# A change to a kernel

A Trainium2 kernel in Tile. Each change is traced through the code before it is run; then its result is given, and at the end why.

## The inputs

From the reference program:

~~~python
D_MODEL = 1024
BATCH = 1
SEQ = 1024
DEPTH = 2
DEC_BATCH = 8
DEC_SEQ = 16
PAST_LEN = 128
CHUNK = 64
EPS = 1e-6
A_WIDTH = 256
A_GROUPS = 4
A_GDIM = A_WIDTH // A_GROUPS
A_CHUNK = 128
B_WIDTH = 256
B_KW = 31
C_HEADS = 8
C_NOPE = 64
C_ROPE = 32
C_VDIM = 64
C_QRANK = 256
C_KVRANK = 128
C_WIDTH = C_HEADS * C_VDIM
ROPE_THETA = 10000.0
Q_BLOCK = 128
MEM_LEN = 256
MEM_HEADS = 4
MEM_HDIM = 128
MEM_WIDTH = MEM_HEADS * MEM_HDIM
D_FF = 4 * D_MODEL
IN_WIDTH = 2 * A_WIDTH + 2 * B_WIDTH + C_QRANK + C_KVRANK + C_ROPE
MIX_WIDTH = A_WIDTH + B_WIDTH + C_WIDTH
kernel_name = 'hybrid_streaming_encoder_step'
~~~

The reference program's inputs, by name, type and shape:

~~~text
x_prompt: float32 [1, 1024, 1024]
x_sample: float32 [8, 16, 1024]
mem_prompt: float32 [1, 256, 1024]
cache_mla_latent: float32 [2, 8, 128, 128]
cache_mla_krope: float32 [2, 8, 128, 32]
cache_conv: float32 [2, 8, 30, 256]
cache_mem_k: float32 [2, 8, 256, 4, 128]
cache_mem_v: float32 [2, 8, 256, 4, 128]
norm_mix_g: float32 [2, 1024]
w_in: float32 [2, 1024, 1440]
a_norm_g: float32 [2, 256]
a_ws: float32 [2, 4, 128, 128]
a_bs: float32 [2, 4, 128]
b_dw_w: float32 [2, 31, 256]
b_dw_b: float32 [2, 256]
b_ln_g: float32 [2, 256]
b_ln_b: float32 [2, 256]
c_qa_g: float32 [2, 256]
c_w_uq: float32 [2, 256, 768]
c_kva_g: float32 [2, 128]
c_w_ukv: float32 [2, 128, 1024]
c_qn_g: float32 [2, 64]
c_qr_g: float32 [2, 32]
c_kn_g: float32 [2, 64]
c_kr_g: float32 [2, 32]
w_out: float32 [2, 1024, 1024]
norm_mem_g: float32 [2, 1024]
mem_norm_g: float32 [2, 1024]
w_mq: float32 [2, 1024, 512]
w_mk: float32 [2, 1024, 512]
w_mv: float32 [2, 1024, 512]
w_mo: float32 [2, 512, 1024]
m_q_g: float32 [2, 128]
m_k_g: float32 [2, 128]
norm_ffn_g: float32 [2, 1024]
w_ff1: float32 [2, 1024, 4096]
w_ff2: float32 [2, 4096, 1024]
~~~

## The kernel

This version passes the check below. Parts that the changes do not touch are left out, as marked.

~~~python
import bisect
import heapq
import math
from contextlib import contextmanager
import numpy as np
import concourse.bass as bass
import concourse.tile as tile
from concourse import bacc, mybir
from concourse.bass_utils import run_bass_kernel_spmd
F32 = mybir.dt.float32
F32R = mybir.dt.float32r
AF = mybir.ActivationFunctionType
ALU = mybir.AluOpType
AX = mybir.AxisListType
EPS = 1e-6
NEG = -1e30
L = 2
D = 1024
T = 1152
CW = 384
NCH = 3
N_G, N_S = 6, 1
GROUPS = 3
CO = (2, 0, 1)
NT = 9
NPR = 4
DFF = 4096
NB = DFF // 256
W_F = 21000
W_R = 36048
KEEP = 6144
BIAS = 400.0
RAW_F = 4096
W_RAW = 2048
W_T = 1664
C_NMIX, C_NMEM, C_NFFN, C_MEMN, C_LNG, C_QG, C_KG = 0, 8, 16, 24, 32, 34, 35
C_QA, C_TAP, C_CB, C_LNB, C_MQG = 36, 38, 100, 102, 104
NCOL = 105
B_AN, B_KVA, B_QR, B_QRS, B_KR, B_KRS, B_MK = 0, 256, 384, 416, 448, 480, 512
B_BS = 640
NBC = 896
K_ID, K_M1024, K_M256, K_NH, K_NE, K_EPS, K_SM, K_CM = 0, 128, 256, 384, 400, 406, 407, 431
NK = 433
K_TRIL, K_COS, K_SIN = 433, 561, 849
# ... lines 45 to 51 left out
    half = 16
# ... lines 53 to 71 left out
class Buf:
    def __init__(self, arena, lo, n):
        self.arena, self.lo, self.n = arena, lo, n
        self.ap = arena.ap[:, lo:lo + n]
    def v(self, *dims):
        names = "abcdef"[:len(dims)]
        n = 1
        for d in dims:
            n *= d
        return self.ap[:, 0:n].rearrange("p (" + " ".join(names) + ") -> p " + " ".join(names), **dict(zip(names, dims)))
    def free(self):
        self.arena.release(self)
class Halves:
    def __init__(self, bh, bl):
        self.bufs, self.h, self.l, self.done = (bh, bl), bh.ap, bl.ap, 0.0
    def free(self):
        for b in self.bufs:
            b.free()
class Rows:
    def __init__(self, bufs, n):
        self.bufs, self.n = bufs, n
    def h(self, k, s=slice(None)):
        return self.bufs[k].ap[:, 0:self.n][:, s]
    def l(self, k, s=slice(None)):
        return self.bufs[k].ap[:, self.n:2 * self.n][:, s]
    def free(self):
        for b in self.bufs:
            b.free()
class Arena:
    def __init__(self, enc, ap, lo, hi, name):
        self.enc, self.ap, self.name = enc, ap, name
        self.segs = [(lo, hi, 0.0)]
        self.used, self.peak = 0, 0
    def find(self, n, end=0):
        now = self.enc.now()
        best = None
        i, segs = 0, self.segs
        while i < len(segs):
            j = i
            while j + 1 < len(segs) and segs[j + 1][0] == segs[j][1]:
                j += 1
            lo, hi = segs[i][0], segs[j][1]
            if hi - lo >= n:
                starts = {lo, hi - n}
                for s in segs[i:j + 1]:
                    if s[0] + n <= hi:
                        starts.add(s[0])
                    if s[1] - n >= lo:
                        starts.add(s[1] - n)
                for a in sorted(starts):
                    t = max(s[2] for s in segs[i:j + 1] if s[0] < a + n and s[1] > a)
                    left = min(a - lo, hi - a - n)
                    key = (-a,) if end > 0 else (a,) if end < 0 else (max(t - now, 0.0), left > 0, hi - lo, left, a)
                    if best is None or key < best[0]:
                        best = (key, a, t)
            i = j + 1
        return best
    def fits(self, n):
        run, end = 0, None
        for a, b, _ in self.segs:
            run = run + (b - a) if a == end else b - a
            end = b
            if run >= n:
                return True
        return False
    def left(self):
        return sum(b - a for a, b, _ in self.segs)
    def alloc(self, n, end=0):
        best = self.find(n, end)
        if best is None:
            raise MemoryError(f"{self.name}: {n} words wanted, used {self.used}, free {self.segs}")
        _, lo, t = best
        out = []
        for a, b, s in self.segs:
            if a < lo:
                out.append((a, min(b, lo), s))
            if b > lo + n:
                out.append((max(a, lo + n), b, s))
        self.segs = sorted(x for x in set(out) if x[1] > x[0])
        self.used += n
        self.peak = max(self.peak, self.used)
        b = Buf(self, lo, n)
        b.t = t
        self.enc.after(t)
        return b
    def release(self, buf):
        self.used -= buf.n
        self.segs = sorted(self.segs + [(buf.lo, buf.lo + buf.n, self.enc.last())])
class Thread:
    def __init__(self, gen, prio, tc, seq, name):
        self.gen, self.prio, self.tc, self.pe, self.seq, self.name, self.cond = gen, prio, tc, 0.0, seq, name, None
SPECIAL = {AF.Exp: "L", AF.Ln: "L", AF.Gelu: "G", AF.Tanh: "G"}
SETS = {"L": "natural_log_exp_and_others", "G": "gelu_and_others"}
class Enc:
    def __init__(self, tc, io, psg, pss, arena_f, arena_r, dram):
        self.tc, self.nc, self.io = tc, tc.nc, io
        self.psg, self.pss = psg, pss
        self.e = {"PE": 0.0, "DMA": 0.0}
        self.busy = {"ACT": [], "DVE": [], "POOL": []}
        self.threads, self.events, self.seq = [], {}, 0
        self.cur = Thread(None, 0, 0.0, 0, "start")
        self.gfree, self.sfree = [0.0] * N_G, [0.0] * N_S
        self.F = Arena(self, arena_f, 0, W_F, "F")
        self.AR = Arena(self, arena_r, 0, W_R, "R")
        self.table, self.table_ins, self.table_ops = None, None, []
        self.yscr, self.xscr, self.kvscr = dram
    def now(self):
        return max(self.e["PE"], self.cur.tc)
    def last(self):
        return max(self.cur.tc, self.cur.pe)
    def after(self, t):
        self.cur.tc = max(self.cur.tc, t)
    def gap(self, eng, t, cost):
        b = self.busy[eng]
        i = bisect.bisect_right(b, (t, math.inf))
        if i and b[i - 1][1] > t:
            t = b[i - 1][1]
        while i < len(b) and b[i][0] < t + cost:
            t = max(t, b[i][1])
            i += 1
        return t, i
    def op(self, eng, cost, lat=90.0):
        th = self.cur
        if eng == "PE":
            fin = max(self.e["PE"], th.tc) + cost
            self.e["PE"] = fin
            th.pe = fin + 170.0
        elif eng == "DMA":
            fin = max(self.e[eng], th.tc, th.pe) + cost
            self.e[eng] = fin
            th.tc = fin + lat
        else:
            t, i = self.gap(eng, max(th.tc, th.pe), cost)
            b = self.busy[eng]
            b.insert(i, (t, t + cost))
            if len(b) > 400:
                del b[:200]
            th.tc = t + cost + lat
    @contextmanager
    def fork(self):
        th = self.cur
        tc, pe = th.tc, th.pe
        yield
        th.side = max(th.tc, th.pe)
        th.tc, th.pe = tc, pe
    def spawn(self, gen, prio, name, tc=None):
        self.seq += 1
        t = Thread(gen, prio, self.last() if tc is None else tc, self.seq, name)
        self.threads.append(t)
        return t
    def plan(self):
        while self.threads:
            run = [t for t in self.threads if t.cond is None or t.cond()]
            if not run:
                raise RuntimeError("stuck: " + ", ".join(t.name for t in self.threads)
                                   + f" F {self.F.used} {self.F.segs} R {self.AR.used} {self.AR.segs}")
            now = self.e["PE"]
            ready = [t for t in run if t.tc <= now]
            th = min(ready, key=lambda t: (t.prio, t.seq)) if ready else min(run, key=lambda t: (t.tc, t.prio, t.seq))
            self.cur, th.cond = th, None
            try:
                th.cond = next(th.gen)
            except StopIteration:
                self.threads.remove(th)
    def set(self, *name, t=None):
        self.events[name] = self.last() if t is None else t
    def wait(self, *name):
        while name not in self.events:
            yield lambda: name in self.events
        if self.events[name] > self.cur.tc:
            self.after(self.events[name])
            yield
    def A(self, arena, n, end=0, keep=None):
        ok = lambda: arena.fits(n) and (keep is None or arena.left() - n >= keep())
        while not ok():
            yield ok
        b = arena.alloc(n, end)
        if b.t > self.e["PE"]:
            yield
        return b
    def rows(self, arena, k):
        bs = []
        for _ in range(k):
            b = yield from self.A(arena, 2 * CW, 1)
            bs.append(b)
        return Rows(bs, CW)
    def pair(self, n, end=0, keep=None):
        bh = yield from self.A(self.AR, n, end, None if keep is None else lambda: keep() + n)
        bl = yield from self.A(self.AR, n, end)
        return Halves(bh, bl)
    def _slot(self, free):
        if self.cur.tc > self.e["PE"]:
            yield
        while not free:
            yield lambda: bool(free)
        t = heapq.heappop(free)
        if t > self.cur.tc:
            self.after(t)
            yield
    def G(self):
        yield from self._slot(self.gfree)
        return self.psg.tile([128, 512], F32, name="g", tag="g")
    def S(self):
        yield from self._slot(self.sfree)
        return self.pss.tile([128, 1024], F32, name="s", tag="s")
    def RG(self):
        heapq.heappush(self.gfree, self.last())
    def RS(self):
        heapq.heappush(self.sfree, self.last())
    @staticmethod
    def n(ap):
        n = 1
        for d in ap.shape[1:]:
            n *= d
        return n
    @staticmethod
    def psum(ap):
        return ap.tensor.space == bass.MemoryType.PSUM if hasattr(ap.tensor, "space") else False
    def act(self, out, in_, func, bias=None, scale=None, accum_out=None):
        kw = {}
        c = self.n(in_) / 1.2 + 90.0
        for k, x in (("bias", bias), ("scale", scale)):
            if x is not None:
                kw[k] = x
                c += 0.0 if isinstance(x, float) else 60.0
        if accum_out is not None:
            kw["accum_out"] = accum_out
            c += 93.0
        kind = SPECIAL.get(func)
        if kind and kind != self.table:
            p = self.nc.scalar.preload_act_table_set(SETS[kind])
            for o in self.table_ops + ([self.table_ins] if self.table_ins else []):
                self._order(p, o)
            self.table, self.table_ins, self.table_ops = kind, p, []
            self.op("ACT", 1300.0)
        i = self.nc.scalar.activation(out, in_, func, **kw)
        if kind:
            self._order(i, self.table_ins)
            self.table_ops.append(i)
        self.op("ACT", c)
    def _order(self, a, b):
        self.tc.add_manual_dep(
            a.ins, b.ins.name,
            mybir.DependencyInfo(mybir.DependencyClass.NoSync, mybir.DependencyReason.DATA),
            reason="table order")
    def acopy(self, out, in_):
        self.nc.scalar.copy(out, in_)
        self.op("ACT", self.n(out) / 1.2 + 90.0)
    def vtt(self, out, a, b, op):
        self.nc.vector.tensor_tensor(out=out, in0=a, in1=b, op=op)
        self.op("DVE", self.n(out) / 0.96 + 66.0)
    def ptt(self, out, a, b, op):
        self.nc.gpsimd.tensor_tensor(out=out, in0=a, in1=b, op=op)
        n = self.n(out)
        self.op("POOL", n * 2.1 + 147.0 if op != ALU.pow else n * 165.0 + 298.0)
    def pick(self, cd, cp, bias=0.0):
        t = max(self.cur.tc, self.cur.pe)
        return self.gap("DVE", t, cd)[0] + cd + bias <= self.gap("POOL", t, cp)[0] + cp
    def tt(self, out, a, b, op, bias=0.0):
        n = self.n(out)
        (self.vtt if self.pick(n / 0.96 + 66, n * 2.1 + 147, bias) else self.ptt)(out, a, b, op)
    def scl(self, x, s):
        n = self.n(x)
        t = max(self.cur.tc, self.cur.pe)
        e = lambda eng, c: self.gap(eng, t, c)[0] + c
        ends = (e("ACT", n / 1.2 + 152), e("DVE", n / 1.92 + 130) + BIAS, e("POOL", n * 1.15 + 130) + 100)
        if ends[0] == min(ends):
            self.act(x, x, AF.Copy, scale=s)
        elif ends[1] == min(ends):
            self.vts(x, x, s, None, ALU.mult)
        else:
            self.pts(x, x, s, 0.0, ALU.mult, ALU.add)
    def vts(self, out, a, s1, s2, o0, o1=None, fast=True):
        kw = dict(op0=o0)
        if o1 is not None:
            kw["op1"] = o1
        self.nc.vector.tensor_scalar(out, a, s1, s2, **kw)
        self.op("DVE", self.n(out) / (1.92 if fast else 0.96) + (66.0 if isinstance(s1, float) else 128.0))
    def pts(self, out, a, s1, s2, o0, o1):
        self.nc.gpsimd.tensor_scalar(out, a, s1, s2, op0=o0, op1=o1)
        self.op("POOL", self.n(out) * 1.15 + 130.0)
    def ts(self, out, a, s1, s2, o0, o1):
        n = self.n(out)
        (self.vts if self.pick(n / 1.92 + 66, n * 1.15 + 130) else self.pts)(out, a, s1, s2, o0, o1)
    def stt(self, out, a, s, b, o0, o1):
        self.nc.vector.scalar_tensor_tensor(out, a, s, b, op0=o0, op1=o1)
        self.op("DVE", self.n(out) / 0.96 + (66.0 if isinstance(s, float) else 128.0))
    def red(self, out, in_, op, **kw):
        self.nc.vector.tensor_reduce(out, in_, axis=AX.X, op=op, **kw)
        self.op("DVE", self.n(in_) / 0.96 + 66.0)
    def recip(self, x):
        self.nc.vector.reciprocal(x, x)
        self.op("DVE", 70.0 + 8.0 * self.n(x))
    def vset(self, ap, val):
        self.nc.vector.memset(ap, val)
        self.op("DVE", 75.0)
    def pset(self, ap, val):
        self.nc.gpsimd.memset(ap, val)
        self.op("POOL", self.n(ap) * 0.6 + 80.0)
    def dma(self, out, in_):
        self.nc.sync.dma_start(out, in_)
        n = self.n(out) * out.shape[0] * 4
        self.op("DMA", 60.0 + n / 220.0, 1900.0)
    def dma_r(self, out, in_):
        self.dma(out.bitcast(F32), in_.bitcast(F32))
    def mm(self, out, a, b, start, stop, rate=1.0, **kw):
        self.nc.tensor.matmul(out, a, b, start=start, stop=stop, **kw)
        n = self.n(b)
        if a.dtype == F32R:
            c = n * 0.4236 if n > 128 else 213.0
        else:
            c = 4 * max(n, 54) * 0.4236
        self.op("PE", c * rate)
    def mm3(self, out, ah, al, bh, bl, start, stop):
        self.mm(out, ah, bh, start, False)
        self.mm(out, ah, bl, False, False)
        self.mm(out, al, bh, False, stop)
    def tr(self, out, in_):
        self.nc.tensor.transpose(out, in_, self.ident)
        self.op("PE", 109.0)
    def split(self, h, l, src, ps=False):
        n = self.n(src)
        t = max(self.cur.tc, self.cur.pe)
        ca, cd = n / 1.2 + 90, n / (0.96 if ps else 1.92) + 66
        if self.gap("ACT", t, ca)[0] + ca <= self.gap("DVE", t, cd)[0] + cd:
            self.acopy(h, src)
        else:
            self.nc.vector.tensor_copy(h, src)
            self.op("DVE", n / (0.96 if ps else 1.92) + 66.0)
        (self.vtt if ps else self.tt)(l, src, h.bitcast(F32), ALU.subtract)
    def split_scaled(self, h, l, src, g):
        self.act(h, src, AF.Copy, scale=g)
        self.stt(l, src, g, h.bitcast(F32), ALU.mult, ALU.subtract)
    def tmp(self, n):
        return self.TF.alloc(n)
    def sm(self, n):
        if self.smp + n > self.SM.n:
            self.smp = 0
        a = self.SM.ap[:, self.smp:self.smp + n]
        self.smp += n
        return a
    def col(self, l, c):
        return self.cols.ap[:, l * NCOL + c:l * NCOL + c + 1]
    def w_jobs(self):
        io, j = self.io, []
        mkv = lambda l: [((n, l), io[n][l, i], 1024, None) for n in ("mk", "mv") for i in range(4)]
        for l in range(L):
            for i in range(4):
                j.append((("fm", l), io["wfm"][l, i], 1024, None))
            if l == 0:
                for i in range(L):
                    j += mkv(i)
            for i in range(4):
                j.append((("y", l), io["wy"][l, i], 832, None))
            for i in range(4, 6):
                j.append((("fm", l), io["wfm"][l, i], 1024, None))
            for i in range(2):
                j.append((("x", l), io["wx"][l, i], 1024, None))
            for i in range(NPR):
                j.append((("qk", l), io["wqk"][l, i], 640, None))
            for i in range(8):
                j.append((("wo", l), io["wo"][l, i], 1024, ("qkv", l, 3)))
            for i in range(4):
                j.append((("mq", l), io["mq"][l, i], 1024, None))
            for i in range(4):
                j.append((("mo", l), io["mo"][l, i], 1024, ("mq1", l)))
            for b in range(NB + 1):
                if b < NB:
                    for i in range(2):
                        j.append((("w1", l), io["w1"][l, 2 * b + i], 1024, None))
                if b > 0:
                    for i in range(2):
                        j.append((("w2", l), io["w2"][l, 2 * (b - 1) + i], 1024, None))
        return j
    def raw(self, n):
        ok = lambda: self.RAW.fits(n) or self.F.fits(RAW_F)
        while not ok():
            yield ok
        t = [a.find(m)[2] if a.fits(m) else math.inf for a, m in ((self.RAW, n), (self.F, RAW_F))]
        return (self.RAW if t[0] <= max(t[1], self.e["DMA"]) else self.F).alloc(n)
    def loader(self):
        for i, (name, src, n, gate) in enumerate(self.w_jobs()):
            if gate:
                yield from self.wait(*gate)
            while self.w_out >= self.w_lim:
                yield lambda: self.w_out < self.w_lim
            b = yield from self.pair(n, -1, lambda: self.keep)
            if i:
                raw = yield from self.raw(n)
                self.dma(raw.ap, src)
            else:
                raw = self.w_first
                self.after(raw.done)
            self.loads += 1
            yield
            self.split(b.h, b.l, raw.ap)
            raw.free()
            b.done = self.cur.tc
            self.wq.setdefault(name, []).append(b)
            self.w_out += 1
            self.cur.tc = max(self.e["DMA"] - 4000.0, 0.0)
            yield
    def W(self, *name):
        while not self.wq.get(name):
            yield lambda: bool(self.wq.get(name))
        b = self.wq[name].pop(0)
        self.w_out -= 1
        if b.done > self.cur.tc:
            self.after(b.done)
            yield
        return b
    def ssq(self, acc, x, first):
        if first:
            self.act(acc.ap, x, AF.Square)
        else:
            t = self.tmp(acc.n)
            self.act(t.ap, x, AF.Square)
            self.tt(acc.ap, acc.ap, t.ap, ALU.add)
            t.free()
    def rstd(self, r, ms):
        a = self.tmp(self.n(ms))
        self.act(r, ms, AF.Ln, bias=self.eps)
        self.act(r, r, AF.Exp, scale=-0.5)
        self.act(a.ap, r, AF.Square)
        self.stt(a.ap, ms, EPS, a.ap, ALU.add, ALU.mult)
        self.stt(r, a.ap, 3.0, r, ALU.subtract, ALU.mult)
        a.free()
    def small_rstd(self, ss, ne):
        self.ptt(ss, ss, ne, ALU.add)
        self.ptt(ss, ss, self.nhalf[:, 0:self.n(ss)], ALU.pow)
    def pow_rstd(self, ss, scale):
        n = self.n(ss)
        self.pts(ss, ss, scale, EPS, ALU.mult, ALU.add)
        self.ptt(ss, ss, self.nhalf[:, 0:n], ALU.pow)
# ... lines 506 to 544 left out
    def use(self, *name):
        while name not in self.events:
            yield lambda: name in self.events
        return self.events[name]
    def start(self):
        nc, io, F = self.nc, self.io, self.F
        self.cols, self.bcb = F.alloc(NCOL * L), F.alloc(NBC)
        self.kc = F.alloc(NK)
        k = self.kc.ap
        self.ident = k[:, K_ID:K_ID + 128]
        self.m1024 = k[:, K_M1024:K_M1024 + 128]
        self.m256 = k[:, K_M256:K_M256 + 128]
        self.nhalf = k[:, K_NH:K_NH + 16]
        self.ne = k[:, K_NE:K_NE + 6]
        self.eps = k[:, K_EPS:K_EPS + 1]
        self.tabs = F.alloc(576)
        tf = F.alloc(W_T)
        self.TF = Arena(self, F.ap, tf.lo, tf.lo + tf.n, "T")
        raw = F.alloc(W_RAW)
        self.RAW = Arena(self, F.ap, raw.lo, raw.lo + raw.n, "RAW")
        self.SM, self.smp = F.alloc(256), 0
        self.w_lim = 6
        self.wq, self.w_out, self.keep, self.loads = {}, 0, 9216, 0
        self.acc, self.xn, self.r, self.rt = {}, [None] * NCH, [None] * NCH, [None] * NCH
        self.rts = F.alloc(3 * NCH).ap
        self.XF = [None] * NCH
        gains = [self.cols.ap[:, l * NCOL:(l + 1) * NCOL] for l in range(L)]
        self.ahead(gains[0], io["cols"][0])
        self.fetch_x(0, (0, 1))
        self.w_first = self.RAW.alloc(1024)
        self.w_first.done = self.ahead(self.w_first.ap, io["wfm"][0, 0])
        self.fetch_x(0, (2, 3))
        self.ahead(k, io["kc"][:, 0:NK])
        self.ahead(gains[1], io["cols"][1])
        for g in gains:
            cl = lambda a, b, r=slice(None): g[r, a:b]
            for c, f in ((cl(0, C_NMEM), -0.5), (cl(C_NMEM, C_NFFN), 0.5), (cl(C_NFFN, C_QG), -0.5),
                         (cl(C_QG, C_KG, slice(0, 64)), math.sqrt(64.0 / 96.0)),
                         (cl(C_QG, C_KG, slice(64, 96)), math.sqrt(32.0 / 96.0)),
                         (cl(C_KG, C_QA, slice(0, 64)), 8.0)):
                with self.fork():
                    self.after(3000.0 if g is gains[0] else 14000.0)
                    self.vts(c, c, f, None, ALU.mult)
        self.spawn(self.first_x(), 0, "first_x", 0.0)
        self.spawn(self.loader(), 0, "loader", 0.0)
        self.spawn(self.dense(), 8, "dense", 0.0)
        self.plan()
    def ahead(self, out, in_):
        with self.fork():
            self.cur.tc = self.cur.pe = 0.0
            self.dma(out, in_)
        return self.cur.side
    def fetch_x(self, c, parts):
        if self.XF[c] is None:
            self.XF[c] = self.F.alloc(3072)
        for p in parts:
            k = 2 * p
            t = self.ahead(self.XF[c].ap[:, k * CW:(k + 2) * CW], self.io["x"][c, :, k * CW:(k + 2) * CW])
            self.set("x", c, k, t=t)
            self.set("x", c, k + 1, t=t)
    def first_x(self):
        for c in range(NCH):
            if c:
                while self.loads < 4:
                    yield lambda: self.loads >= 4
                self.fetch_x(c, range(4))
            x = self.XF[c].v(8, CW)
            a = self.F.alloc(CW)
            self.acc[(0, C_NMIX, c)] = a
            for k in range(8):
                yield from self.wait("x", c, k)
                self.ssq(a, x[:, k], k == 0)
            self.set("acc", 0, C_NMIX, c)
        mem = yield from self.A(self.F, 2048)
        t = self.ahead(mem.ap, self.io["mem"])
        self.spawn(self.mem_kv(mem), 9, "mem_kv", t)
    def mem_kv(self, mem):
        io, F = self.io, self.F
# ... lines 623 to 641 left out
        self.cur.tc = t0
# ... lines 643 to 700 left out
        self.keep = 6 * T
        self.w_lim = 4
# ... lines 703 to 738 left out
    def dense(self):
        for c in range(NCH):
            self.spawn(self.norm(0, c, C_NMIX, "drop"), 1, f"norm{c}")
        for l in range(L):
            self.l = l
            yield from self.mixer_in(l)
            yield from self.mixer_out(l)
            yield from self.cross(l)
            yield from self.ffn(l)
    def prod(self, ps, n, w, rhs, nk):
        for k in range(nk):
            ks = slice(k * 128, k * 128 + 128)
            h, lo = rhs(k)
            self.mm3(ps[:, 0:n], w.h[:, ks], w.l[:, ks], h, lo, k == 0, k == nk - 1)
            if k % 3 == 2:
                yield
    def fm(self, w, c):
        ps = yield from self.G()
        d = self.xn[c]
        yield from self.prod(ps, CW, w, lambda k: (d.h(k), d.l(k)), 8)
        return ps
    def mixer_in(self, l):
        nc, io, F, AR = self.nc, self.io, self.F, self.AR
        z = []
        ws = []
        for _ in range(4):
# ... lines 765 to 809 left out
        for _ in range(2):
            b = yield from self.pair(T, 1)
            self.cq.append(b)
        self.lat = yield from self.pair(T, 1)
# ... lines 814 to 817 left out
        for _ in range(4):
# ... lines 819 to 871 left out
        self.keep = KEEP
# ... lines 873 to 914 left out
        cq, lat = self.cq, self.lat
        cs = slice(c * CW, (c + 1) * CW)
        done = 0.0
# ... lines 918 to 951 left out
    def tables(self, l):
        v3 = lambda a: a.rearrange("p (t d) -> p t d", t=NT)
        cs = self.F.alloc(576)
        self.dma(cs.ap, self.io["kc"][:, K_COS:K_SIN + 288])
        cos, sin = v3(cs.ap[:, 0:288]), v3(cs.ap[:, 288:576])
        bc = lambda c: self.bcb.ap[:, c:c + 32].unsqueeze(1).broadcast_to([128, NT, 32])
        self.cgq, self.sgq = v3(self.tabs.ap[:, 0:288]), v3(self.tabs.ap[:, 288:576])
        self.tabk = self.F.alloc(576)
        for o, a, b in ((self.cgq, cos, B_QR), (self.sgq, sin, B_QRS),
                        (v3(self.tabk.ap[:, 0:288]), cos, B_KR), (v3(self.tabk.ap[:, 288:576]), sin, B_KRS)):
            self.ptt(o, a, bc(b), ALU.mult)
        cs.free()
# ... lines 964 to 998 left out
    def conv(self, l, z):
        F = self.F
# ... lines 1001 to 1044 left out
        done = self.last()
# ... lines 1046 to 1063 left out
    def attention(self, l):
        F, AR = self.F, self.AR
# ... lines 1066 to 1070 left out
        cq, lat, krv = self.cq, self.lat, self.kr.v(NT, 32)
        self.f_keep = 4096
        for pr in range(NPR):
# ... lines 1074 to 1077 left out
            V = yield from self.pair(1024, 1)
# ... lines 1079 to 1084 left out
            for t in range(NT):
                yield from self.wait("lat", l, t // 3)
                ts = slice(t * 128, t * 128 + 128)
                tb = yield from self.A(F, 384, 0, lambda: self.f_keep)
# ... lines 1089 to 1128 left out
    def heads(self, l):
        AR, F = self.AR, self.F
        self.qk, self.qks, self.qk_live = {}, {}, 0
# ... lines 1132 to 1171 left out
    def units(self, l):
        self.vleft = {}
        yield from self.wait("lat", l, 2)
        self.groups, self.vq = 0, []
        for h in range(2 * NPR):
# ... lines 1177 to 1183 left out
            for p in (0, 3, 1, 2):
# ... lines 1185 to 1188 left out
                for qi in range(2):
                    i = 2 * p + qi
                    w = 128 * (i + 1)
                    P = yield from self.A(self.F, 256 * (p + 1))
                    S = yield from (self.S() if p >= 2 else self.G())
# ... lines 1194 to 1202 left out
                    P = P.ap
# ... lines 1204 to 1219 left out
    def values(self, l, h, p, Ps):
        AR, pr = self.AR, h // 2
        V, _ = self.V[pr]
        t8 = lambda a: a.rearrange("p (t n) -> p t n", t=8)
        Vh, Vl = t8(V.h), t8(V.l)
        pts = []
        self.vq.append((h, p))
        for jb in range(p + 1):
            b = yield from self.pair(512, 0, lambda: 0 if self.vq[0] == (h, p) else 4096)
            ps = yield from self.G()
            for jj in range(2):
                for qi in range(2):
                    j = 2 * jb + jj
                    self.tr(ps[:, jj * 256 + qi * 128:jj * 256 + qi * 128 + 128], Ps[qi].ap[:, j * 128:j * 128 + 128])
            with self.fork():
                self.split(b.h, b.l, ps, True)
                self.RG()
            b.done = self.cur.side
            pts.append(b)
            yield
        for b in Ps:
            b.free()
        self.groups -= 1
        ps = yield from self.G()
        nj = 2 * p + 2
        for jb in range(p + 1):
            b = pts[jb]
            self.after(b.done)
            yield
            for j in (2 * jb, 2 * jb + 1):
                o = (j % 2) * 256
                self.mm3(ps[:, 0:256], Vh[:, j], Vl[:, j], b.h[:, o:o + 256], b.l[:, o:o + 256], j == 0, j == nj - 1)
            b.free()
        r = slice((h % 2) * 64, (h % 2) * 64 + 64)
        y = self.yc[pr]
        cs = slice(p * 256, p * 256 + 256)
        self.split(y.h[r, cs], y.l[r, cs], ps[r, 0:256], True)
        self.RG()
        self.vq.remove((h, p))
        self.vleft[pr] -= 1
        if not self.vleft[pr]:
            V.free()
            self.set("yc", l, pr)
    def sample(self, l):
        io, F, AR = self.io, self.F, self.AR
# ... lines 1265 to 1270 left out
        raw = rb.ap
# ... lines 1272 to 1278 left out
        for pr in range(NPR):
# ... lines 1280 to 1329 left out
            for hh in range(2):
                S = yield from self.G()
# ... lines 1332 to 1337 left out
                P = yield from self.A(F, 384)
# ... lines 1339 to 1383 left out
    def fill_ring(self, l):
        AR = self.AR
        for pr in range(2):
            yield from self.wait("yc", l, pr)
            yield from self.wait("ys", l, pr)
            y = self.yc[pr]
            for c in range(NCH):
                cs = slice(c * CW, (c + 1) * CW)
                self.dma_r(self.yscr[c, :, 4 + pr, 0], y.h[:, cs])
                self.dma_r(self.yscr[c, :, 4 + pr, 1], y.l[:, cs])
            self.yc[pr].free()
            yield
        self.ring = {}
        for c in CO:
            for ct in range(2):
                yield from self.wait("ya", l, c, ct)
                yield from self.wait("yb", l, c, ct)
            yield from self.wait("qkv", l, 3)
            bs = []
            for i in range(6):
                b = yield from self.A(AR, 2 * CW, 1, lambda: self.keep)
                self.dma_r(b.v(2, CW), self.yscr[c, :, i])
                bs.append(b)
            self.ring[c] = Rows(bs, CW)
            self.set("ring", l, c)
            yield
            b = yield from self.A(self.F, 3072)
            self.XF[c] = b
            self.dma(b.ap, self.io["x"][c] if l == 0 else self.xscr[c])
            self.set("xf", l, c)
            yield
    def mixer_out(self, l):
        def rhs(c):
            def f(k):
                if k < 6:
                    return self.ring[c].h(k), self.ring[c].l(k)
                d = self.yc[k - 4]
                return d.h[:, c * CW:(c + 1) * CW], d.l[:, c * CW:(c + 1) * CW]
            return f
        for pr in range(NPR):
            yield from self.wait("yc", l, pr)
            yield from self.wait("ys", l, pr)
        self.keep = 0
        for m0 in range(0, 8, 4):
            ws = []
            for _ in range(4):
                w = yield from self.W("wo", l)
                ws.append(w)
            for c in CO:
                if m0 == 0:
                    yield from self.wait("ring", l, c)
                    yield from self.wait("xf", l, c)
                for mi in range(4):
                    ps = yield from self.G()
                    yield from self.prod(ps, CW, ws[mi], rhs(c), 8)
                    self.residual(l, c, m0 + mi, ps, C_NMEM)
                    if c == CO[-1]:
                        ws[mi].free()
                if m0 == 4:
                    self.ring[c].free()
                    self.spawn(self.norm(l, c, C_NMEM, None), 1, f"norm{c}")
        self.yc[2].free()
        self.yc[3].free()
    def residual(self, l, c, m, ps, stat=None, lnorm=None):
        x = self.XF[c].v(8, CW)
        with self.fork():
            self.vtt(x[:, m], x[:, m], ps[:, 0:CW], ALU.add)
            self.RG()
            if stat is not None:
                ln = l if lnorm is None else lnorm
                if m == 0:
                    self.acc[(ln, stat, c)] = self.F.alloc(CW)
                self.ssq(self.acc[(ln, stat, c)], x[:, m], m == 0)
                if m == 7:
                    self.set("acc", ln, stat, c)
    def cross(self, l):
        io, F, AR = self.io, self.F, self.AR
        self.om = {}
        self.mkv = []
        for _ in range(8):
# ... lines 1464 to 1471 left out
        wq = []
        for _ in range(4):
            w = yield from self.W("mq", l)
            wq.append(w)
        self.keep = 9216
        self.cross_left, self.cross_busy = NCH, 0
        for i, c in enumerate(CO):
# ... lines 1479 to 1495 left out
            if i == 1:
                self.set("mq1", l)
            self.spawn(self.cross_chunk(l, c), 3, "cross_chunk")
        for w in wq:
            w.free()
        ws = []
        for _ in range(4):
            w = yield from self.W("mo", l)
            ws.append(w)
        self.keep = 18432 + 9216
        for c in range(NCH):
            yield from self.wait("om", l, c)
            o = self.om[c]
            for m in range(8):
                w = ws[m // 2]
                ps = yield from self.G()
# ... lines 1512 to 1528 left out
        done = self.cur.tc
# ... lines 1530 to 1549 left out
    def cross_chunk(self, l, c):
        F, AR = self.F, self.AR
# ... lines 1552 to 1557 left out
        for pr in range(2):
            while self.cross_busy == 2:
                yield lambda: self.cross_busy < 2
            if c != CO[0]:
                yield from self.wait("mq", l, c, nt - 1)
            self.cross_busy += 1
            if pr == 0:
# ... lines 1565 to 1569 left out
            for tt in range(nt):
                yield from self.wait("mq", l, c, tt)
                qb, r = self.mqs[(c, tt)]
                q = qb.v(2, 4, 128)
                S = yield from self.G()
# ... lines 1575 to 1578 left out
                P = yield from self.A(F, 512)
# ... lines 1580 to 1647 left out
    def cache(self):
        while not self.mc:
            yield lambda: bool(self.mc)
        b = self.mc.pop(0)
        self.after(b.done)
        yield
        return b
    def cross_sample(self, l, q, r):
        io, F = self.io, self.F
# ... lines 1657 to 1659 left out
        for h in range(4):
            S = yield from self.G()
# ... lines 1662 to 1669 left out
            P = yield from self.A(F, 512)
# ... lines 1671 to 1705 left out
        while 2 not in self.om:
# ... lines 1707 to 1713 left out
        yield from self.wait("om2", l)
        self.set("om", l, 2)
    def ffn(self, l):
        F, AR = self.F, self.AR
        last = NB - 1
        hid, w2 = {}, {}
        for c in range(NCH):
            yield from self.wait("xn", l, C_NFFN, c)
        hb6 = []
        for _ in range(2 * NCH):
            b = yield from self.rows(AR, 2)
            hb6.append(b)
        self.keep = 0
        def up(b):
            for m in range(2):
                w = yield from self.W("w1", l)
                for c in range(NCH):
                    if m == 0:
                        hid[(b, c)] = hb6.pop(0)
                    hb = hid[(b, c)]
                    ps = yield from self.fm(w, c)
                    t = self.tmp(CW)
                    rs = yield from self.use("r", l, C_NFFN, c)
                    with self.fork():
                        self.after(rs)
                        self.stt(t.ap, ps[:, 0:CW], 0.0, self.r[c].ap, ALU.min, ALU.mult)
                        self.RG()
                        self.act(t.ap, t.ap, AF.Square)
                        self.split(hb.h(m), hb.l(m), t.ap)
                        hb.t = self.last()
                        t.free()
                    if b == last and m == 1:
                        self.xn[c].free()
                        self.r[c].free()
                w.free()
        def get2(b):
            w2[b] = []
            for _ in range(2):
                w = yield from self.W("w2", l)
                w2[b].append(w)
# ... lines 1754 to 1786 left out
        if l + 1 < L:
            self.keep = 18432 + 6 * T
        for c in range(NCH):
            yield from down(last - 1, c)
            yield from down(last, c)
        for b in (last - 1, last):
            for w in w2[b]:
                w.free()
    def run(self):
        self.mqs = {}
        self.start()
OUTS = dict(
    o_y=(NCH, 128, 8 * CW), o_lat=(L, NT, 128, 128), o_kr=(L, 128, 288), o_cp=(L, 128, 2, 30), o_cs=(L, 128, 2, 8, 30),
    o_mk=(L, 2, 128, 512), o_mv=(L, 2, 128, 512), o_gv=(L, 128, 256))
def _lay_out(a):
    f = lambda n: np.asarray(a[n])
    o = {}
    X = np.concatenate([f("x_prompt")[0], f("x_sample").reshape(128, D)], 0)
    o["x"] = X.reshape(NCH, CW, 8, 128).transpose(0, 3, 2, 1).reshape(NCH, 128, 8 * CW)
    o["mem"] = f("mem_prompt")[0].reshape(256, 8, 128).transpose(2, 1, 0).reshape(128, 2048)
    o["kc"] = _constants()
# ... lines 1808 to 1827 left out
    mo = kt(f("w_mo"), 128)
# ... lines 1829 to 1840 left out
    bs = np.repeat(f("a_bs").reshape(L, 2, 2, 1, 128), 64, 3).reshape(L, 2, 128, 128).transpose(0, 2, 1, 3).reshape(L, 128, 256)
# ... lines 1842 to 1848 left out
def body(tc, io):
    with tc.tile_pool(name="mem", bufs=1) as mem, \
            tc.tile_pool(name="psg", bufs=N_G, space=bass.MemoryType.PSUM) as psg, \
            tc.tile_pool(name="pss", bufs=N_S, space=bass.MemoryType.PSUM) as pss, \
            tc.tile_pool(name="scr", bufs=1, space=bass.MemoryType.DRAM) as dr:
        af = mem.tile([128, W_F], F32, name="arena_f")
        ar = mem.tile([128, W_R], F32R, name="arena_r")
        yscr = dr.tile([NCH, 128, 6, 2, CW], F32R, name="yscr")
        xscr = dr.tile([NCH, 128, 8 * CW], F32, name="xscr")
        kvscr = dr.tile([L, 4, 128, 1024], F32R, name="kvscr")
# ... lines 1859 to 1861 left out
def kernel(**inputs):
    arrays = _lay_out(inputs)
    nc = bacc.Bacc("TRN2", target_bir_lowering=False, num_devices=1, dynamic_dma_scratch_size=1024)
    io = {k: nc.dram_tensor(k, v.shape, mybir.dt.from_np(v.dtype), kind="ExternalInput").ap() for k, v in arrays.items()}
    for k, s in OUTS.items():
        io[k] = nc.dram_tensor(k, s, F32, kind="ExternalOutput").ap()
# ... lines 1868 to 1873 left out
    lat = np.asarray(r["o_lat"])
# ... lines 1875 to 1884 left out
~~~

## The check

Each version is built for the chip and then run in the instruction-level simulator with its race detector on. The run must end, and the outputs must be finite and agree with the reference within bounds. A version can fail by a data race, a semaphore race, a deadlock, NaN or inf, wrong values, a read of memory that it has not written, or a refusal by the build. The simulator fills memory that was never written with NaN and refuses most reads of bytes that still belong to an earlier tile. Tile gives a tile its slot at its first write; tiles of one tag take their slots in the order in which the code first writes them, while other ready work may be reordered; a deadlock over slots is found when the kernel is built.

## Change 1, to the kernel above

~~~diff
--- before.py
+++ after.py
@@ -31,6 +31,7 @@
 KEEP = 6144
 BIAS = 400.0
 RAW_F = 4096
+RAW_N = 2
 W_RAW = 2048
 W_T = 1664
 C_NMIX, C_NMEM, C_NFFN, C_MEMN, C_LNG, C_QG, C_KG = 0, 8, 16, 24, 32, 34, 35
@@ -88,12 +89,16 @@
         for b in self.bufs:
             b.free()
 class Rows:
-    def __init__(self, bufs, n):
-        self.bufs, self.n = bufs, n
+    def __init__(self, bufs, n, k):
+        self.bufs, self.n, self.per = bufs, n, len(bufs) // k
+    def part(self, k, half, s):
+        b = self.bufs[k * self.per + half * (self.per - 1)].ap
+        o = half * self.n * (2 - self.per)
+        return b[:, o:o + self.n][:, s]
     def h(self, k, s=slice(None)):
-        return self.bufs[k].ap[:, 0:self.n][:, s]
+        return self.part(k, 0, s)
     def l(self, k, s=slice(None)):
-        return self.bufs[k].ap[:, self.n:2 * self.n][:, s]
+        return self.part(k, 1, s)
     def free(self):
         for b in self.bufs:
             b.free()
@@ -174,6 +179,7 @@
         self.F = Arena(self, arena_f, 0, W_F, "F")
         self.AR = Arena(self, arena_r, 0, W_R, "R")
         self.table, self.table_ins, self.table_ops = None, None, []
+        self.queues = {}
         self.yscr, self.xscr, self.kvscr = dram
     def now(self):
         return max(self.e["PE"], self.cur.tc)
@@ -193,9 +199,10 @@
     def op(self, eng, cost, lat=90.0):
         th = self.cur
         if eng == "PE":
-            fin = max(self.e["PE"], th.tc) + cost
-            self.e["PE"] = fin
-            th.pe = fin + 170.0
+            t = max(self.e["PE"], th.tc)
+            self.e["PE"] = t + cost
+            th.pe = t + cost + 170.0
+            self.queue(eng, t)
         elif eng == "DMA":
             fin = max(self.e[eng], th.tc, th.pe) + cost
             self.e[eng] = fin
@@ -207,6 +214,18 @@
             if len(b) > 400:
                 del b[:200]
             th.tc = t + cost + lat
+            self.queue(eng, t)
+    def queue(self, eng, t):
+        self.queues.setdefault(eng, []).append((t, len(self.queues.get(eng, ())), self.nc.cur_bb.bb.instructions[-1]))
+    def fix_order(self):
+        for q in self.queues.values():
+            q.sort(key=lambda x: x[:2])
+            for (_, _, a), (_, _, b) in zip(q, q[1:]):
+                self._after(b, a)
+    def _after(self, a, b):
+        self.tc.add_manual_dep(
+            a, b.name, mybir.DependencyInfo(mybir.DependencyClass.NoSync, mybir.DependencyReason.DATA),
+            reason="planned order")
     @contextmanager
     def fork(self):
         th = self.cur
@@ -249,12 +268,12 @@
         if b.t > self.e["PE"]:
             yield
         return b
-    def rows(self, arena, k):
+    def rows(self, arena, k, per=1):
         bs = []
-        for _ in range(k):
-            b = yield from self.A(arena, 2 * CW, 1)
+        for _ in range(k * per):
+            b = yield from self.A(arena, 2 * CW // per, 1)
             bs.append(b)
-        return Rows(bs, CW)
+        return Rows(bs, CW, k)
     def pair(self, n, end=0, keep=None):
         bh = yield from self.A(self.AR, n, end, None if keep is None else lambda: keep() + n)
         bl = yield from self.A(self.AR, n, end)
@@ -443,34 +462,47 @@
                     for i in range(2):
                         j.append((("w2", l), io["w2"][l, 2 * (b - 1) + i], 1024, None))
         return j
-    def raw(self, n):
-        ok = lambda: self.RAW.fits(n) or self.F.fits(RAW_F)
+    def raw(self, n, more):
+        spare = lambda: more and self.raw_f < RAW_N and self.F.fits(RAW_F)
+        ok = lambda: self.RAW.fits(n) or spare()
         while not ok():
             yield ok
-        t = [a.find(m)[2] if a.fits(m) else math.inf for a, m in ((self.RAW, n), (self.F, RAW_F))]
-        return (self.RAW if t[0] <= max(t[1], self.e["DMA"]) else self.F).alloc(n)
+        t = [self.RAW.find(n)[2] if self.RAW.fits(n) else math.inf, self.F.find(RAW_F)[2] if spare() else math.inf]
+        a = self.RAW if t[0] <= max(t[1], self.e["DMA"]) else self.F
+        b = a.alloc(n)
+        self.raw_f += a is self.F
+        return b
+    def fetch(self):
+        for i, (name, src, n, gate) in enumerate(self.w_jobs()):
+            if i:
+                raw = yield from self.raw(n, name[0] not in ("qk", "wo", "mq", "mo"))
+                self.dma(raw.ap, src)
+                raw.done = self.cur.tc
+            else:
+                raw = self.w_first
+            self.raws.append((name, n, gate, raw))
+            self.loads += 1
+            self.cur.tc = max(self.e["DMA"] - 4000.0, 0.0)
+            yield
     def loader(self):
-        for i, (name, src, n, gate) in enumerate(self.w_jobs()):
+        for _ in self.w_jobs():
+            while not self.raws:
+                yield lambda: bool(self.raws)
+            name, n, gate, raw = self.raws.pop(0)
             if gate:
                 yield from self.wait(*gate)
             while self.w_out >= self.w_lim:
                 yield lambda: self.w_out < self.w_lim
+            self.cur.tc = 0.0
             b = yield from self.pair(n, -1, lambda: self.keep)
-            if i:
-                raw = yield from self.raw(n)
-                self.dma(raw.ap, src)
-            else:
-                raw = self.w_first
-                self.after(raw.done)
-            self.loads += 1
+            self.after(raw.done)
             yield
             self.split(b.h, b.l, raw.ap)
             raw.free()
+            self.raw_f -= raw.arena is self.F
             b.done = self.cur.tc
             self.wq.setdefault(name, []).append(b)
             self.w_out += 1
-            self.cur.tc = max(self.e["DMA"] - 4000.0, 0.0)
-            yield
     def W(self, *name):
         while not self.wq.get(name):
             yield lambda: bool(self.wq.get(name))
@@ -563,7 +595,7 @@
         raw = F.alloc(W_RAW)
         self.RAW = Arena(self, F.ap, raw.lo, raw.lo + raw.n, "RAW")
         self.SM, self.smp = F.alloc(256), 0
-        self.w_lim = 6
+        self.w_lim, self.raws, self.raw_f = 6, [], 0
         self.wq, self.w_out, self.keep, self.loads = {}, 0, 9216, 0
         self.acc, self.xn, self.r, self.rt = {}, [None] * NCH, [None] * NCH, [None] * NCH
         self.rts = F.alloc(3 * NCH).ap
@@ -586,6 +618,7 @@
                     self.after(3000.0 if g is gains[0] else 14000.0)
                     self.vts(c, c, f, None, ALU.mult)
         self.spawn(self.first_x(), 0, "first_x", 0.0)
+        self.spawn(self.fetch(), 0, "fetch", 0.0)
         self.spawn(self.loader(), 0, "loader", 0.0)
         self.spawn(self.dense(), 8, "dense", 0.0)
         self.plan()
@@ -1404,7 +1437,7 @@
                 b = yield from self.A(AR, 2 * CW, 1, lambda: self.keep)
                 self.dma_r(b.v(2, CW), self.yscr[c, :, i])
                 bs.append(b)
-            self.ring[c] = Rows(bs, CW)
+            self.ring[c] = Rows(bs, CW, 6)
             self.set("ring", l, c)
             yield
             b = yield from self.A(self.F, 3072)
@@ -1502,7 +1535,7 @@
         for _ in range(4):
             w = yield from self.W("mo", l)
             ws.append(w)
-        self.keep = 18432 + 9216
+        self.keep = 18432 + 9216 + 1024
         for c in range(NCH):
             yield from self.wait("om", l, c)
             o = self.om[c]
@@ -1720,15 +1753,15 @@
         for c in range(NCH):
             yield from self.wait("xn", l, C_NFFN, c)
         hb6 = []
-        for _ in range(2 * NCH):
-            b = yield from self.rows(AR, 2)
-            hb6.append(b)
-        self.keep = 0
         def up(b):
             for m in range(2):
                 w = yield from self.W("w1", l)
                 for c in range(NCH):
                     if m == 0:
+                        if b < 2:
+                            r = yield from self.rows(AR, 2, 2)
+                            self.keep -= 2 * 2 * CW + (1024 if (b, c) == (1, 2) else 0)
+                            hb6.append(r)
                         hid[(b, c)] = hb6.pop(0)
                     hb = hid[(b, c)]
                     ps = yield from self.fm(w, c)
@@ -1795,6 +1828,7 @@
     def run(self):
         self.mqs = {}
         self.start()
+        self.fix_order()
 OUTS = dict(
     o_y=(NCH, 128, 8 * CW), o_lat=(L, NT, 128, 128), o_kr=(L, 128, 288), o_cp=(L, 128, 2, 30), o_cs=(L, 128, 2, 8, 30),
     o_mk=(L, 2, 128, 512), o_mv=(L, 2, 128, 512), o_gv=(L, 128, 256))
~~~

### Trace

1. Hunks in order.
- `RAW_N = 2`: a new bound.
- `Rows` gains `k`, `per` and `part`, so that a logical row may live in one 768-word buffer or two 384-word buffers.
- `queues`, `queue`, `fix_order`, `_after`: record planned starts for PE, ACT, DVE and POOL, then add NoSync edges along each sorted queue.
- `rows(..., per)`: two small allocations per row.
- `raw` gains `more`. `fetch` now issues the weight DMAs and `loader` only splits. `raws` and `raw_f` are new.
- `Rows(bs, CW, 6)` in `fill_ring`; `keep` grows by 1024 in `cross`; `ffn` allocates hidden rows inside `up`; `run` calls `fix_order`.

2. `Rows` with `per=1`. `fill_ring` passes six buffers and `k=6`, so `per = 1`. `part(k, 0)` takes buffer k at o = 0, and `part(k, 1)` takes buffer k at `1 * 384 * (2 - 1)` = 384. That equals the old 0:384 and 384:768. The DMA still writes `b.v(2, CW)`, high half first. The layout closes.

3. `Rows` with `per=2`. `rows(AR, 2, 2)` allocates four buffers of `2 * 384 // 2` = 384 words and calls `Rows(bs, 384, 2)`, so `per` = 2. Row 0 high is buffer 0 and row 0 low is buffer 1; row 1 uses buffers 2 and 3. The offset is `half * n * 0` = 0, inside 384 words. The writer `self.split(hb.h(m), hb.l(m), t.ap)` and any reader share these accessors. `free` loops over all four. Closed.

4. Row counts in `ffn`. The old loop made six `Rows` of 1536 words, 9216 in all. The new code makes one for each (b, c) with b in 0, 1 and c in 0..2, which is also six. For b = 0, c = 0 it appends and pops the same item. For b = 1 each (b, c) again appends one and pops one; the total stays six. At b = 2 nothing is added and `hb6.pop(0)` needs a returned item. Supply matches the old version; the return in `down` is left out.

5. `keep` arithmetic. `cross` sets 18432 + 9216 + 1024 = 28672. `up` subtracts 1536 six times (9216), plus 1024 at (1, 2), 10240 in all. It reaches zero if 18432 has been subtracted as the three `xn` buffers are made (3 × 6144). Would the loader stall if not? AR has 36048 words, less 18432 for `xn`, leaving 17616. With keep 10240 a pair of 1024 passes, since 17616 − 1024 ≥ 10240 + 1024. With 28672 it would not pass. The lines of `norm` and `cross` that could lower `keep` are left out, so this is not decided by printed lines. The constants fit only a lowering elsewhere, because 10240 is exactly the part beyond `xn`.

6. `fetch` and `loader`. Job 0: `raw = self.w_first`, whose `done` was set in `start`; it is appended, the loader pops it, `after(raw.done)` runs, it is split and freed. Job 1: the DMA writes a fresh raw buffer, `raw.done = self.cur.tc` includes the 1900 ns latency, and the tuple is appended in job order. The two threads walk lists of equal length, and `raws` is FIFO, so each name meets its own bytes. The data dependency itself is on `raw.ap`, which Tile tracks. `self.raws` and `raw_f` are set in `start` before `spawn(self.fetch())`. `raw.arena` exists on `Buf`.

7. Can the raw buffers lock the planner? RAW has 2048 words, so two jobs of 1024. F gives at most two more by `self.raw_f < RAW_N`. For `wo` with gate `("qkv", l, 3)` the loader waits, while `fetch` holds at most four buffers. Those hold no weight pair, and earlier jobs are already split, so the gate's producers have their weights. `qk`, `wo`, `mq` and `mo` never take F. The decrement uses the same arena test as the increment. Closed except for F demand in left-out code.

8. PE planned order. `t = max(self.e["PE"], th.tc)`, then `e["PE"] = t + cost`. Starts rise in program order, and ties break by index. So the PE edges reproduce code order, and first writes of tag "g" and tag "s" keep the order that slots need. No slot inversion follows.

9. ACT, DVE and POOL order. `gap` may place a program-later op before an earlier one. Could an edge oppose a true dependency? Within a thread, each next op starts at `max(tc, pe)`, and `tc` is the previous end plus 90. Across threads, `wait` applies `self.events[name]`, `alloc` applies the release time, and `_slot` applies the free time. `loader` sets `self.cur.tc = 0.0`, but then `pair` and `after(raw.done)` restore both limits before `split`. These paths give producer start before consumer start.

10. Forks. `residual` resets `tc`, and the sum into `acc` for m + 1 does not carry the end of m. In `mixer_out` the bases are one product apart, 24 matmuls × about 163 ns = 3.9 µs. Equal-cost first fit from a later base cannot land earlier on the same engine, and `tt` picks by the earlier end. No inversion on an ordinary trip. In `ffn`, `self.r[c].free()` follows the fork and records a time that can precede the forked `stt` read. A reuse planned on the same engine in that window would oppose the hazard; no printed line shows such a reuse.

11. Table loads. `_order(p, o)` binds a preload after all earlier special ops in program order. Could the plan put it before one? `rstd` places Ln and Exp 90 ns apart, so a 1300 ns preload does not fit between them. A softmax Exp far ahead of ACT could admit one, but the Gelu and Exp sites are left out. `sm` also reuses its 256 words without times. Both stay possible rather than shown.

12. Recorded instruction. Each printed helper calls `op` directly after its one engine call, so `instructions[-1]` is that call. In `act`, the preload is recorded before the activation is created, and `_order` adds no instruction. DMA ops are not queued. The NoSync edge joins instructions of one engine. The Trainium skill's VectorE page warns that a same-engine read after a write still needs a semaphore. The tracked data dependency is an additional edge derived from accesses, and nothing printed removes it.

13. Weighing. No new operand is illegal, and the layouts and counts close. The riskiest new access is the loader's read of a raw buffer written by another thread's DMA; `raws` order and `self.after(raw.done)` with tracked access close it. The strongest remaining danger is a cycle between planned-order edges and an untimed dependency, a deadlock at build; the unseen lowering of `keep` comes next. Neither is established by printed lines, so the forecast is a pass with real doubt.

Verdict before the run: it passes the check (chance of passing: 62 in 100).

### Result

The version deadlocked.

~~~text
DeadlockException: Deadlock detected!
  line 1902, in kernel: with tile.TileContext(nc) as tc:
~~~

## Trying a fix

The message reports only a deadlock at the `TileContext` exit, line 1902; it names no instruction. `fix_order` binds every neighbour pair in the planned order, yet `gap` can place a later-written operation before an earlier one. `act` shows an unprotected case: one thread books a 1300 ns preload after a backlog; another thread's later-written Exp fits a shorter gap before it. `_order(i, self.table_ins)` puts Exp after the preload, while `_after(b, a)` puts the preload after Exp: a likely cycle. `sm` reuse and `self.r[c].free()` after its fork allow the same inversion. A repair must keep every planned edge agreeing with written order. Floors in `act` would mend only tables, so `fix_order` is the place that covers all.

~~~diff
--- before.py
+++ after.py
@@ -221,6 +221,11 @@
         for q in self.queues.values():
             q.sort(key=lambda x: x[:2])
-            for (_, _, a), (_, _, b) in zip(q, q[1:]):
-                self._after(b, a)
+            prev = []
+            for _, n, b in q:
+                while prev and prev[-1][0] > n:
+                    prev.pop()
+                if prev:
+                    self._after(b, prev[-1][1])
+                prev.append((n, b))
     def _after(self, a, b):
         self.tc.add_manual_dep(
~~~

Each added edge now runs from a lower recorded index to a higher one, as data, table and slot dependencies do, so the printed recorders can form no cycle. All matmul edges stay, and the other engines keep planned edges that agree with written order. Inverted pairs become free, so part of the plan is no longer forced. The remaining risks are a left-out helper that records one instruction twice, making a self-edge, and a data fault that the deadlock hid. Both seem smaller than the closed fault. Chance of passing: 77 in 100.

The patched version passed the check.

The pass confirms that the planned edges in `fix_order` took part in the deadlock and that the patch cures it for the check, though not which pair closed the cycle; the patched version was not run on a chip. "A repair must keep every planned edge agreeing with written order" is too strong: agreement with the dependencies suffices. The patch gives up forcing planned inversions, harmless ones included.

## Why change 1 failed

The deciding rule is that planned edges, taken together with the access, slot and table edges, must leave no cycle. It comes from the code: Tile draws its dependencies in code order, while `fix_order` sorts by estimated start. The message gives only the deadlock, and an untimed data hazard could be the pair as well as a table load.

Before the change the same `_order` calls were harmless, because no added edge fixed queue order by estimated time; `gap` shaped the estimates and, through them, the choice of engine and the order in which the threads wrote their code.

On a chip. The build stops while the instructions are being ordered, so no program exists and nothing reaches a chip.

The trace in hindsight. Step 11 came to the place and left it. "a 1300 ns preload does not fit between them" examined one thread's Ln and Exp. Not examined was the other direction: once `kind == self.table`, another thread's activation of 384 columns, with no operand that adds cost, needs 384/1.2 + 90 = 410 ns. It can take a hole before the planned preload, and the printed `gap` and `act` show no time that links the two.

Across threads, step 9 checked only that `wait`, `alloc` and `_slot` give "producer start before consumer start", though table edges pass through none of them, and by step 10's own case the release time that `alloc` applies can precede the last read. Step 12 treated the tracked dependency as reassurance; an added edge opposing it makes the cycle.

Step 10's early `self.r[c].free()` keeps its early time in the patched version, but a recorded reuse written after the read can no longer be bound in front of it.

To carry over. When a change adds queue-order edges, check that they leave no cycle together with every existing dependency, manual table-load edges included. Where the order comes from estimated starts, it is enough that the source of each dependency is estimated to start before its target, across threads too. Where that does not hold, sorting topologically over the dependencies, or keeping only the edges that agree with written order, also avoids a cycle.
